# Reworked background projection schedule in the band-attention phase: store-ahead of one more query/key block, a new staging buffer, multi-item prefetch and group-gated fills

A Trainium2 kernel in Tile, reviewed for correctness before it was run.

## The reference

~~~python
import math
import jax, jax.numpy as jnp
from jax import lax
import numpy as np
D_MODEL = 1024
BATCH = 1
SEQ = 1024
DEPTH = 1
CHUNK = 64
A_HEADS = 8
A_DK = 128
A_DV = 128
A_CONV = 4
A_W = A_HEADS * A_DV
B_HEADS = 16
B_DH = 64
B_W = B_HEADS * B_DH
B_PREV_CHUNKS = 8
B_MAX_REL = 256
B_REL_SIZE = CHUNK - 1 + B_MAX_REL + 1
D_FF = 2816
FFN_CONV = 3
N_BRANCHES = 2
IN_SPLITS = (3 * A_W, 4 * A_W, 4 * A_W + A_HEADS, 4 * A_W + 2 * A_HEADS,
             4 * A_W + 2 * A_HEADS + B_W, 4 * A_W + 2 * A_HEADS + 2 * B_W,
             4 * A_W + 2 * A_HEADS + 3 * B_W)
IN_COLS = 4 * A_W + 2 * A_HEADS + 3 * B_W + N_BRANCHES * D_MODEL
DEEPNORM_ALPHA = (2.0 * DEPTH) ** 0.25
DEEPNORM_BETA = (8.0 * DEPTH) ** -0.25
LN_EPS = 1e-5
RMS_EPS = 1e-6
L2_EPS = 1e-6
NEG_INF = -1e30
kernel_name = "hybrid_deltanet_bandattn_convffn_deepnorm_adaln"
def layernorm(x, g, b):
    xf = x.astype(jnp.float32)
    mu = jnp.mean(xf, axis=-1, keepdims=True)
    var = jnp.mean(jnp.square(xf - mu), axis=-1, keepdims=True)
    y = (xf - mu) * lax.rsqrt(var + LN_EPS) * g.astype(jnp.float32) + b.astype(jnp.float32)
    return y.astype(x.dtype)
def causal_dwconv(x, w):
    k_width, ch = w.shape
    return lax.conv_general_dilated(
        x, w[:, None, :].astype(x.dtype), window_strides=(1,), padding=[(k_width - 1, 0)],
        dimension_numbers=("NWC", "WIO", "NWC"), feature_group_count=ch)
def l2norm(x):
    return x * lax.rsqrt(jnp.sum(jnp.square(x), axis=-1, keepdims=True) + L2_EPS)
def chunk_gated_delta_rule(q, k, v, g, beta):
    b_, s_, h_, dk = q.shape
    dv = v.shape[-1]
    n_chunks = s_ // CHUNK
    def to_chunks(t):
        return t.reshape(b_, n_chunks, CHUNK, h_, -1).transpose(0, 1, 3, 2, 4)
    q, k, v = to_chunks(q), to_chunks(k), to_chunks(v)
    g = g.reshape(b_, n_chunks, CHUNK, h_).transpose(0, 1, 3, 2)
    beta = beta.reshape(b_, n_chunks, CHUNK, h_).transpose(0, 1, 3, 2)
    g = jnp.cumsum(g, axis=-1)
    causal = jnp.tril(jnp.ones((CHUNK, CHUNK), dtype=bool))
    strict = jnp.tril(jnp.ones((CHUNK, CHUNK), dtype=bool), k=-1)
    diff = g[..., :, None] - g[..., None, :]
    decay = jnp.where(causal, jnp.exp(jnp.where(causal, diff, 0.0)), 0.0)
    k_beta = k * beta[..., None]
    v_beta = v * beta[..., None]
    a_low = jnp.where(strict, jnp.einsum("bnhid,bnhjd->bnhij", k_beta, k) * decay, 0.0)
    eye = jnp.eye(CHUNK, dtype=jnp.float32)
    rhs = jnp.concatenate([v_beta, k_beta * jnp.exp(g)[..., None]], axis=-1)
    sol = lax.linalg.triangular_solve(a_low + eye, rhs, left_side=True, lower=True,
                                      unit_diagonal=True)
    u = sol[..., :dv]
    w = sol[..., dv:]
    qk = jnp.where(causal, jnp.einsum("bnhid,bnhjd->bnhij", q, k) * decay, 0.0)
    def step(state, inp):
        q_n, k_n, u_n, w_n, qk_n, g_n = inp
        v_new = u_n - jnp.einsum("bhck,bhkv->bhcv", w_n, state)
        o_n = (jnp.einsum("bhck,bhkv->bhcv", q_n * jnp.exp(g_n)[..., None], state)
               + jnp.einsum("bhij,bhjv->bhiv", qk_n, v_new))
        g_last = g_n[..., -1]
        k_dec = k_n * jnp.exp(g_last[..., None] - g_n)[..., None]
        state = state * jnp.exp(g_last)[..., None, None] + jnp.einsum("bhck,bhcv->bhkv", k_dec, v_new)
        return state, o_n
    xs = tuple(jnp.moveaxis(t, 1, 0) for t in (q, k, u, w, qk, g))
    state0 = jnp.zeros((b_, h_, dk, dv), jnp.float32)
    _, o = lax.scan(step, state0, xs)
    return o.transpose(1, 0, 3, 2, 4).reshape(b_, s_, h_, dv)
def gated_deltanet(qkv, z, beta_raw, a_raw, conv_w, a_log, dt_bias, norm_w):
    b_, s_, _ = qkv.shape
    qkv = jax.nn.silu(causal_dwconv(qkv, conv_w))
    q, k, v = jnp.split(qkv.astype(jnp.float32), 3, axis=-1)
    q = l2norm(q.reshape(b_, s_, A_HEADS, A_DK)) * (A_DK ** -0.5)
    k = l2norm(k.reshape(b_, s_, A_HEADS, A_DK))
    v = v.reshape(b_, s_, A_HEADS, A_DV)
    beta = jax.nn.sigmoid(beta_raw.astype(jnp.float32))
    g = -jnp.exp(a_log.astype(jnp.float32)) * jax.nn.softplus(
        a_raw.astype(jnp.float32) + dt_bias.astype(jnp.float32))
    o = chunk_gated_delta_rule(q, k, v, g, beta)
    o = o * lax.rsqrt(jnp.mean(jnp.square(o), axis=-1, keepdims=True) + RMS_EPS)
    o = o * norm_w.astype(jnp.float32) * jax.nn.silu(z.astype(jnp.float32).reshape(b_, s_, A_HEADS, A_DV))
    return o.reshape(b_, s_, A_W).astype(qkv.dtype)
def chunk_band_attention(q, k, v, rel_bias):
    b_, s_, h_, dh = q.shape
    n_chunks = s_ // CHUNK
    pad = B_PREV_CHUNKS * CHUNK
    band = (B_PREV_CHUNKS + 1) * CHUNK
    k_pad = jnp.pad(k, ((0, 0), (pad, 0), (0, 0), (0, 0)))
    v_pad = jnp.pad(v, ((0, 0), (pad, 0), (0, 0), (0, 0)))
    qi = np.arange(CHUNK)[:, None]
    kj = np.arange(band)[None, :]
    dist = pad + qi - kj
    idx = np.clip(dist, -(CHUNK - 1), B_MAX_REL) + (CHUNK - 1)
    bias = rel_bias.astype(jnp.float32)[:, idx]
    key_chunk = jnp.arange(band) // CHUNK
    scale = dh ** -0.5
    def one_chunk(n):
        q_n = lax.dynamic_slice_in_dim(q, n * CHUNK, CHUNK, axis=1)
        k_n = lax.dynamic_slice_in_dim(k_pad, n * CHUNK, band, axis=1)
        v_n = lax.dynamic_slice_in_dim(v_pad, n * CHUNK, band, axis=1)
        valid = (n - B_PREV_CHUNKS + key_chunk) >= 0
        s = jnp.einsum("bqhd,bkhd->bhqk", q_n, k_n).astype(jnp.float32) * scale + bias
        s = jnp.where(valid, s, NEG_INF)
        p = jax.nn.softmax(s, axis=-1).astype(v.dtype)
        return jnp.einsum("bhqk,bkhd->bqhd", p, v_n)
    out = lax.map(one_chunk, jnp.arange(n_chunks))
    return out.transpose(1, 0, 2, 3, 4).reshape(b_, s_, h_ * dh)
def setup_inputs(seed: int = 0) -> dict:
    key = jax.random.key(seed)
    ks = jax.random.split(key, 24)
    def nrm(k, shape, scale):
        return jax.random.normal(k, shape, jnp.float32) * scale
    L = DEPTH
    x = nrm(ks[0], (BATCH, SEQ, D_MODEL), 1.0)
    c = nrm(ks[1], (BATCH, D_MODEL), 1.0)
    w_ada = nrm(ks[2], (L, D_MODEL, 6 * D_MODEL), D_MODEL ** -0.5)
    b_ada = nrm(ks[3], (L, 6 * D_MODEL), 0.02)
    w_in = nrm(ks[4], (L, D_MODEL, IN_COLS), D_MODEL ** -0.5)
    b_gate = nrm(ks[5], (L, N_BRANCHES * D_MODEL), 0.1)
    conv_a = nrm(ks[6], (L, A_CONV, 3 * A_W), A_CONV ** -0.5)
    a_log = jnp.log(jax.random.uniform(ks[7], (L, A_HEADS), jnp.float32, minval=1.0, maxval=16.0))
    dt = jnp.exp(jax.random.uniform(ks[8], (L, A_HEADS), jnp.float32,
                                    minval=math.log(1e-3), maxval=math.log(1e-1)))
    dt_bias = dt + jnp.log(-jnp.expm1(-dt))
    norm_a = 1.0 + nrm(ks[9], (L, A_DV), 0.05)
    rel_bias = nrm(ks[10], (L, B_HEADS, B_REL_SIZE), 0.2)
    w_branch_a = nrm(ks[11], (L, A_W, D_MODEL), A_W ** -0.5)
    w_branch_b = nrm(ks[12], (L, B_W, D_MODEL), B_W ** -0.5)
    w_o = nrm(ks[13], (L, D_MODEL, D_MODEL), DEEPNORM_BETA * D_MODEL ** -0.5)
    ln1_g = 1.0 + nrm(ks[14], (L, D_MODEL), 0.05)
    ln1_b = nrm(ks[15], (L, D_MODEL), 0.02)
    w_up = nrm(ks[16], (L, D_MODEL, 2 * D_FF), D_MODEL ** -0.5)
    conv_ffn = nrm(ks[17], (L, FFN_CONV, 2 * D_FF), FFN_CONV ** -0.5)
    b_conv_ffn = nrm(ks[18], (L, 2 * D_FF), 0.02)
    w_down = nrm(ks[19], (L, D_FF, D_MODEL), DEEPNORM_BETA * D_FF ** -0.5)
    ln2_g = 1.0 + nrm(ks[20], (L, D_MODEL), 0.05)
    ln2_b = nrm(ks[21], (L, D_MODEL), 0.02)
    return {"x": x, "c": c, "w_ada": w_ada, "b_ada": b_ada, "w_in": w_in, "b_gate": b_gate,
            "conv_a": conv_a, "a_log": a_log, "dt_bias": dt_bias, "norm_a": norm_a,
            "rel_bias": rel_bias, "w_branch_a": w_branch_a, "w_branch_b": w_branch_b, "w_o": w_o,
            "ln1_g": ln1_g, "ln1_b": ln1_b, "w_up": w_up, "conv_ffn": conv_ffn,
            "b_conv_ffn": b_conv_ffn, "w_down": w_down, "ln2_g": ln2_g, "ln2_b": ln2_b}
def reference(x, c, w_ada, b_ada, w_in, b_gate, conv_a, a_log, dt_bias, norm_a, rel_bias,
              w_branch_a, w_branch_b, w_o, ln1_g, ln1_b, w_up, conv_ffn, b_conv_ffn, w_down,
              ln2_g, ln2_b):
    b_, s_, d_ = x.shape
    c_act = jax.nn.silu(c)
    for l in range(DEPTH):
        mod = (c_act @ w_ada[l] + b_ada[l])[:, None, :]
        shift_t, scale_t, gate_t, shift_f, scale_f, gate_f = jnp.split(mod, 6, axis=-1)
        h = x * (1.0 + scale_t) + shift_t
        proj = h @ w_in[l]
        qkv_a, z_a, beta_raw, a_raw, q_b, k_b, v_b, gates = jnp.split(proj, IN_SPLITS, axis=-1)
        o_a = gated_deltanet(qkv_a, z_a, beta_raw, a_raw, conv_a[l], a_log[l], dt_bias[l], norm_a[l])
        o_b = chunk_band_attention(q_b.reshape(b_, s_, B_HEADS, B_DH),
                                   k_b.reshape(b_, s_, B_HEADS, B_DH),
                                   v_b.reshape(b_, s_, B_HEADS, B_DH), rel_bias[l])
        gate_a, gate_b = jnp.split(jax.nn.sigmoid(gates + b_gate[l]), N_BRANCHES, axis=-1)
        merged = gate_a * (o_a @ w_branch_a[l]) + gate_b * (o_b @ w_branch_b[l])
        mix = merged @ w_o[l]
        x = layernorm(DEEPNORM_ALPHA * x + gate_t * mix, ln1_g[l], ln1_b[l])
        h = x * (1.0 + scale_f) + shift_f
        u = causal_dwconv(h @ w_up[l], conv_ffn[l]) + b_conv_ffn[l]
        u_gate, u_val = jnp.split(u, 2, axis=-1)
        ffn = (jax.nn.silu(u_gate) * u_val) @ w_down[l]
        x = layernorm(DEEPNORM_ALPHA * x + gate_f * ffn, ln2_g[l], ln2_b[l])
    return x
_drawn_inputs = setup_inputs
def setup_inputs(seed=0):
    import zlib
    import numpy as np
    out = dict(_drawn_inputs(seed))
    spreads = {}
    factors = {'b_ada': 3.365,
     'b_gate': 8.0,
     'norm_a': 6.548,
     'rel_bias': 8.0,
     'ln1_b': 2.762,
     'b_conv_ffn': 8.0,
     'ln2_b': 2.756}
    for name, (base, spread) in spreads.items():
        noise = np.random.default_rng([zlib.crc32(name.encode()), seed]).standard_normal(out[name].shape)
        drawn = base * np.exp(spread * noise) if base else spread * noise
        out[name] = __import__('jax').numpy.asarray(drawn.astype(out[name].dtype))
    for name, factor in factors.items():
        out[name] = (out[name] * factor).astype(out[name].dtype)
    return out
~~~

## The kernel before

This version passed the check below.

Parts that the change does not touch are left out, as marked.

~~~python
import math
from contextlib import ExitStack, contextmanager, nullcontext
import concourse.bass as bass
import concourse.tile as tile
from concourse import mybir
from concourse.masks import make_identity
from concourse._compat import with_exitstack
F32 = mybir.dt.float32
F32R = mybir.dt.float32r
AF = mybir.ActivationFunctionType
ALU = mybir.AluOpType
AX = mybir.AxisListType
PSUM = bass.MemoryType.PSUM
DRAM = bass.MemoryType.DRAM
P = 128
S = 1024
D = 1024
NK = 8
NT = 8
HA = 8
HB = 16
ALPHA = 2.0 ** 0.25
LN_EPS = 1e-5
RMS_EPS = 1e-6
L2_EPS = 1e-6
NEG = -1e30
PF = 0
PC = 2000
NB = {}
RB = 3
WB = 3
LAG0 = 2
PTR = 0
G0 = 3
HM = 3
GA = (3, 2, 2, 2, 2, 2, 1)
INV0, INV00, INVS, OUT0, OUTS, TAIL0 = 38,180,14,14,8,10
WA, WB0 = 9, 10
EP = (4,12)
OL = (1,3,5)
PO = ((1, 5, 2, 3, 7, 6, 4), (1, 5, 2, 3, 7, 6, 4))
ED = ((4,0),(5,0),(5,1),(6,0))
MS = 6
LP = (2, 10, 5, 6, 14)
FILL = (120, 124, 123, 121, 110, 128, 150, 110)
SHARE = (0.17, 0.28, 0.33, 0.22)
TS = (0,1,2)
PL = (0,1,2,3)
XM = (0,2,4,6,7)
XP = (0,2)
_T, _E0, _E1 = ([f"{n}{i}" for i in range(m)] for n, m in (("T", 4), ("A", 7), ("B", 7)))
def _at(group, step_, n, first=0):
    return tuple((group, first + step_ * i) for i in range(n))
OB = (*_T, *_E0[0::2], *_E1[0:4], *_at("GO", 1024, 4))
MA = (_E1[5], _E1[6], _E0[1], _E0[3], _E0[5], "GT", "SA", "SB")
AT = {
    "wa": (*_E1[0:6], _T[2], _T[3]), "xj": tuple(_E0[2:7]), "h32": (_E1[6], "SA"), "wab": (_E0[0],),
    "acc0": _at("G", 256, 2, 2048), "acc1": _at("G", 512, 2), "v0": _at("G", 128, 4, 2816), "rab": _at("G", 0, 1, 3328), "abt": _at("G", 0, 1, 1024),
    "bb": _at("G", 0, 1, 3456), "mc": _at("G", 2, 4, 3472), "work": ("FT",),
    "tri": _at("C", 0, 1), "tt0": _at("C", 0, 1, 256),
    "hbg": _at("C", 0, 1, 512), "beta": _at("C", 0, 1, 528), "gc": _at("C", 0, 1, 592),
    "eg": _at("C", 0, 1, 656), "al": _at("C", 0, 1, 720), "dtb": _at("C", 0, 1, 728),
    "one": _at("C", 0, 1, 736),
    "tmp": tuple(_T), "dT": _at("G", 0, 1), "fa": _at("G", 0, 1, 1024), "dd": _at("G", 0, 1, 2048),
    "xt": _at("G", 0, 1, 3072), "zd": _at("G", 0, 1, 3584),
    "ft": _at("F", 256, 2), "pr": _at("F", 256, 2, 512), "gt": _at("GG", 512, 2),
    "vn": _at("V", 128, 3), "sn": _at("V", 128, 3, 384), "jk": _at("V", 0, 1, 768),
    **{n: (_E0[i], _E1[i]) for i, n in enumerate(("y0", "y1", "am", "at", "kd", "vs", "sz"))},
    "smss": _at("SM", 16, 2), "smtail": _at("SM", 4, 2, 32),
    **{"sm" + n: _at("SM", 8, 2, 40 + 16 * i)
       for i, n in enumerate(("egl", "kss", "rk", "bk", "bkk", "nbe", "eq", "so", "ro"))},
    "v": (*_T, _E1[5], _E1[6]), "qh": (_E0[0], _E0[4]), "ql": (_E0[1], _E0[5]), "kh": (_E0[2], "GT"),
    "kl": (_E0[3], "SB"), "ob": (_E0[6],), "ph": (_E1[0], _E1[2]), "pl": (_E1[1], _E1[3]),
    "phx": _at("X", 512, 2), "plx": _at("X", 512, 2, 256),
    "bt": _at("GA", 640, 2), "sb": (*_at("GA", 640, 4, 1280), ("FA", 384), ("SE", 0)),
    "ot": (("GA", 3840), ("FA", 0)), "mx": _at("FA", 4, 8, 256),
    "gb": _at("GB", 512, 2), "macc": _at("M", 0, 1),
    "st": _at("ST", 12, 2), "mv": _at("ST", 4, 4, 36), "gtb": (_E1[0],),
    "r": (_E1[3], ("GL", 0)), "x1": _at("GL", 1024, 2, 1024),
    "h2": _at("GL", 0, 1, 3072),
    "t2": ("T0", "T1", "T2", "T3"), "t3": ("A0", "A2", "A4", "A6"), "t4": ("B5", "B6", "A1", "A3"),
    "t2f": (*_at("TE", 512, 2), *_at("TO", 512, 2)),
    "t3f": (*_at("UE", 512, 2), *_at("UO", 512, 2)),
    "wop": ("W3", "W4", "W5", "W6", "W7", "W8", "FT", "B4", "SA"),
    "wop0": ("W3", "W4", "W5", "W6", "W7", "W8", "SA"), "wr": ("W0", "W1", "W2", "GT"),
    "ws": _at("S", 512, 2), "u": _at("U", 512, 2), "cc": ("B0", "B1", "B2"),
    "yy": ("B3", ("GF", 0), ("GF", 1024)), "c5": _at("GF", 512, 2, 2048), "u2": _at("GF", 512, 2, 3072),
    "dop": ("A0", "A2", "A4", "A6", "T0", "T1", "T2", "T3", "W3", "W4", "W5", "W6", "W7", "W8", "FT", "B4",
            *_at("L", 1024, 8)),
    "dwr": ("W0", "W1", "W2", "B5", "B6"), "dgr": (*_at("GR", 512, 2), *_at("GS", 512, 2)),
    "gfb": ("B2",), "gb2": ("B0", "B1"), "gb1": ("SA", "B3"), "sq": ("A1", "A3"),
    "acc": _at("ACC", 1024, 8), "xr": _at("XR", 1024, 4),
}
RINGS = {"d": (0, 1, 2), "c": (3, 4), "m": (5, 6), "i": (7,), "px": (3,), "pm": (4,),
# ... lines 95 to 98 left out
class Pool:
    def __init__(self, pool, bufs):
        self.pool, self.bufs, self.count = pool, bufs, {}
    def tile(self, shape, dtype, *, tag, name, bufs=None):
        n = bufs or self.bufs
        i = self.count.get(tag, 0)
        self.count[tag] = i + 1
        return self.pool.tile(shape, dtype, tag=f"{tag}_{i % n}", name=name, bufs=1)
@contextmanager
def open_pool(tc, name, bufs=1, **kw):
    with tc.tile_pool(name=name, bufs=1, reuse_waits="tile", **kw) as p:
        yield Pool(p, bufs)
@with_exitstack
def hybrid_layer(
# ... lines 113 to 117 left out
):
    nc = tc.nc
    PE, DVE, ACT, POOL, SP = nc.tensor, nc.vector, nc.scalar, nc.gpsimd, nc.sync
    dbg = dbg or {}
    def pool(name, **kw):
        return open_pool(tc, name, **kw)
    def dump(key, src):
        if key in dbg:
            SP.dma_start(dbg[key], src)
    def f(ap):
        return ap.bitcast(F32)
# ... lines 129 to 138 left out
    def split(h, l, src, he, le):
        if he is ACT or isinstance(he, Chain):
            he.copy(h, src)
        else:
            he.tensor_copy(h, src)
        return le.tensor_tensor(l, src, f(h), ALU.subtract).ins
    def load_split(h, l, src, he, le, a=1):
        raw = W.tile([P, 1024], F32, tag="raw", bufs=RB, name=nm("raw"))
        SP.dma_start(raw.rearrange("p (a b) -> p a b", a=a) if a > 1 else raw, src)
        split(h, l, raw, he, le)
    def kview(w, c0, n):
        return w[:, c0:c0 + n].rearrange("(k p) n -> p k n", p=P)
# ... lines 151 to 156 left out
    oa_d = scr.tile([NK, P, S], F32, tag="oa_d", name="oa_d")
    ob_d = scr.tile([NK, P, S], F32, tag="ob_d", name="ob_d")
    x1_d = scr.tile([NT, P, D], F32, tag="x1_d", name="x1_d")
    rel_d = scr.tile([HB, P, 768], F32, tag="rel_d", name="rel_d")
    mod_d = scr.tile([1, 4 * D], F32, tag="mod_d", name="mod_d")
    gcum_d = scr.tile([HA, S], F32, tag="gcum_d", name="gcum_d")
    qk_d = scr.tile([2 * NK, P, S], F32, tag="qk_d", name="qk_d")
    gates_d = scr.tile([2 * NK, P, S], F32, tag="gates_d", name="gates_d")
    ident = cst.tile([P, P], F32, tag="ident", name="ident")
    make_identity(nc, ident)
    mhalf = cst.tile([P, 2 * NT], F32, tag="mhalf", name="mhalf")
    POOL.memset(mhalf, -0.5)
    ones = cst.tile([P, P], F32, tag="ones", name="ones")
    DVE.memset(ones, 1.0)
    VO = {"c": 0, "b_ada": 8, "b_gate": 56, "b_ffn": 72, "conv_a": 116, "norm": 212,
          "ln1g": 213, "ln1b": 221, "conv_f": 229}
    vt = cst.tile([P, 361], F32, tag="vt", name="vt")
    def col(key, i):
        return vt[:, VO[key] + i:VO[key] + i + 1]
    uid = [0]
    def nm(s):
        uid[0] += 1
        return f"{s}_{uid[0]}"
    W = ctx.enter_context(pool("W"))
    hpool = ctx.enter_context(pool("hT"))
    hh = hpool.tile([P, NK, S], F32R, tag="hh", name="hh")
    hl = hpool.tile([P, NK, S], F32R, tag="hl", name="hl")
    slots = ctx.enter_context(pool("slots"))
    banks = ctx.enter_context(tc.tile_pool(name="ps", bufs=1, reuse_waits="tile", space=PSUM))
    turn, groups = {}, {}
    def group(key, slot, n, dtype=F32):
        if slot in ("hh", "hl"):
            groups[key] = hpool.tile([P, n], dtype, tag=slot, name=nm(slot))
        else:
            groups[key] = place(slot, [P, n], dtype, slot)
    def place(at, shape, dtype, name):
        if isinstance(at, str):
            if at[0] == "W":
                i = int(at[1:])
                return W.pool.tile(shape, dtype, tag=f"{('raw', 'wh', 'wl')[i // 3]}_{i % 3}", name=nm(name), bufs=1)
            return slots.tile(shape, dtype, tag=at, name=nm(name))
        v = groups[at[0]][:, at[1]:at[1] + math.prod(shape[1:])]
        if len(shape) == 3:
            v = v.rearrange("p (a b) -> p a b", a=shape[1])
        elif len(shape) == 4:
            v = v.rearrange("p (a b c) -> p a b c", a=shape[1], b=shape[2])
        return v
    def step(ring, seq):
        i = turn.get(ring, 0)
        turn[ring] = i + 1
        return seq[i % len(seq)]
    def ring(key, shape, dtype=F32):
        return place(step(key, AT[key]), shape, dtype, key)
    def pbank(name, ring_):
        b = step("ps_" + ring_, RINGS[ring_])
        return banks.tile([P, 512], F32, tag=f"b{b}", name=name, bufs=1)
# ... lines 213 to 216 left out
    def wblock(src, a, he=ACT, le=POOL):
        wh = W.tile([P, 1024], F32R, tag="wh", bufs=WB, name=nm("wh"))
        wl = W.tile([P, 1024], F32R, tag="wl", bufs=WB, name=nm("wl"))
        load_split(wh, wl, src, he, le, a)
        return (wh.rearrange("p (a b) -> p a b", a=a), wl.rearrange("p (a b) -> p a b", a=a))
    def mm_fm(ps, w, rh, rl, n, ks=range(NK)):
        wh, wl = w
        for k in ks:
            for a, r in ((wh, rh), (wh, rl), (wl, rh)):
                i = PE.matmul(ps, a[:, k, :], r[k][:, 512 * n:512 * n + 512],
                              start=(k == 0 and a is wh and r is rh),
                              stop=(k == NK - 1 and a is wl))
        return i
    hhk = [hh[:, k, :] for k in range(NK)]
# ... lines 231 to 244 left out
    csil = cst.tile([P, NK], F32, tag="csil", name="csil")
# ... lines 246 to 261 left out
    GC = 7 * D + 2 * HA
# ... lines 263 to 308 left out
    LEAD, LAG = 2, LAG0
# ... lines 310 to 323 left out
    for j in range(NK):
# ... lines 325 to 331 left out
        for n in range(2):
            N = slice(512 * n, 512 * n + 512)
# ... lines 334 to 360 left out
    for n in range(2):
        N = slice(512 * n, 512 * n + 512)
# ... lines 363 to 420 left out
    B = [slice(32 * i, 32 * i + 32) for i in range(4)]
# ... lines 422 to 427 left out
    def sm(name, n=NT):
        return ring("sm" + name, [P, n])
    def rsq(v, key, n=NT):
        r_ = sm("r" + key, n)
        POOL.tensor_tensor(r_, v, mhalf[:, 0:n], ALU.pow)
# ... lines 433 to 530 left out
    def blocks_out(h, c):
        am, mm = c["am"], c["mm"]
        fa_d = scr.tile([4, NT, 32, 32], F32, tag="fa_d", bufs=2, name=nm("fa_d"))
# ... lines 534 to 543 left out
    def scores(h, c, g):
        G = slice(4 * g, 4 * g + 4)
# ... lines 546 to 686 left out
    def stage_chain(h, c):
# ... lines 688 to 690 left out
        for t in range(NT):
            if t:
                pks = mtile(nm("pks"), "c")
                lane.matmul(pks[:, 0:P], kT[:, t, :], st_, start=True, stop=True)
                DVE.scalar_tensor_tensor(vs[:, t, :], pks[:, 0:P], c["nbe"][:, t:t + 1],
                                         vs[:, t, :], ALU.mult, ALU.add)
                yield
            pv = mtile(nm("pvn"), "c")
            lane.matmul(pv[:, 0:P], am[:, t, :], vs[:, t, :], start=True, stop=True)
            vn = ring("vn", [P, P])
            ACT.copy(vn, pv[:, 0:P])
            yield
            if t < NT - 1:
                pu = mtile(nm("pu"), "c")
                lane.matmul(pu[:, 0:P], kd[:, t, :], vn, start=True, stop=True)
                sn = ring("sn", [P, P])
                if t == 0:
# ... lines 708 to 711 left out
            po = mtile(nm("po"), "c")
            lane.matmul(po[:, 0:P], at[:, t, :], vn, start=True, stop=(t == 0))
            if t:
                lane.matmul(po[:, 0:P], qT[:, t, :], st_, start=False, stop=True)
            ACT.copy(at[:, t, :], po[:, 0:P])
            sumsq(so[:, t:t + 1], po[:, 0:P], po[:, 0:P])
            st_ = sn
# ... lines 719 to 742 left out
    def qk_block(i):
        def use(n, N, ps):
            gt_ = ring("gt", [P, 512])
            ACT.copy(gt_, ps)
            SP.dma_start(qk_d[i][:, N], gt_)
        return halves("pqk", Q0 + i * P, use)
    def gate_block(j):
        if isinstance(j, tuple):
            return qk_block(j[0])
        def use(n, N, ps):
            gt_ = ring("gt", [P, 512])
            ACT.activation(gt_, ps, AF.Tanh, bias=hbg[:, j:j + 1], scale=0.5)
            SP.dma_start(gates_d[j][:, N], gt_)
        return halves("pgt", GC + j * P, use, pend.pop("g", None))
    def mod_rows(cb):
        C = slice(2 * D + 512 * cb, 2 * D + 512 * cb + 512)
        acc = ring("gt", [P, 512])
        for k0 in range(0, NK, 2):
            rv = W.tile([P, 2, 512], F32, tag="raw", bufs=RB, name=nm("raw"))
# ... lines 762 to 769 left out
        pr_ = mtile(nm("pmod"), "i")
        lane.matmul(pr_, ones, acc, start=True, stop=True)
        row = ring("gt", [P, 512])[0:1, :]
        SP.dma_start(row, b_ada[:, C])
# ... lines 774 to 780 left out
    def wave(stream, offset):
        with tc.high_priority(offset=offset):
            return next(stream, "end") != "end"
    run(gate_block(0))
    run(feed(0, G0, ()))
    lane.pinned = True
    older = None
    for h in range(HA - 1):
        fill, done = feed(h + 1, GA[h], (h, HA - 1)[:1 + (h == HM)]), 0
        total = 4 * 48 + 48 * GA[h] + 32 + 4
        if older is None:
            waves = []
        else:
# ... lines 794 to 801 left out
        for stream, at_ in waves:
            while done < at_:
                done += next(fill, total)
            wave(stream, PC)
        while wave(chain, PC):
            pass
        if older is not None:
            while wave(older, PC):
                pass
        run(fill)
        older = stage_out(h, cs[h])
    oah, oal = hh, hl
    oahk = [oah[:, k, :] for k in range(NK)]
    oalk = [oal[:, k, :] for k in range(NK)]
    hslot = {"qh": Q0, "kh": Q0 + D}
    qk, vts, ma = {}, {}, {}
    def load_w(src):
        return lambda: wblock(kview(*src, P), NK)
    def stored(i):
        return i in EP + LP
    def qk_side(p, key):
        i = (key == "kh") * NK + p
        def load():
            if not stored(i):
                return wblock(kview(w_in2, Q0 + i * P, P), NK)
            raw = W.tile([P, S], F32, tag="raw", bufs=RB, name=nm("raw"))
            SP.dma_start(raw, qk_d[i])
            return raw
        def body(w):
            hi, lo = (ring(key[0] + s_, [P, S], F32R) for s_ in "hl")
            qk.setdefault(p, {}).update({key[0] + "h": hi, key[0] + "l": lo})
            for n in range(2):
                N = slice(512 * n, 512 * n + 512)
                if stored(i):
                    ps = w[:, N]
                else:
                    ps = pbank(nm("pqk"), "qkv")
                    yield from project(ps, w, n)
                if key == "qh":
                    ACT.activation(hi[:, N], ps, AF.Copy, scale=0.125)
                    DVE.scalar_tensor_tensor(lo[:, N], ps, 0.125, f(hi[:, N]), ALU.mult, ALU.subtract)
                else:
                    ACT.copy(hi[:, N], ps)
                    DVE.tensor_tensor(lo[:, N], ps, f(hi[:, N]), ALU.subtract)
        return load, body
    def qk_late(i):
        def body(w):
            raw = W.tile([P, S], F32, tag="raw", bufs=RB, name=nm("raw"))
            for n in range(2):
                N = slice(512 * n, 512 * n + 512)
                ps = pbank(nm("pqk"), "qkv")
                yield from project(ps, w, n)
                ACT.copy(raw[:, N], ps)
                SP.dma_start(qk_d[i][:, N], raw[:, N])
        return lambda: wblock(kview(w_in2, Q0 + i * P, P), NK), body
    def v_proj(g):
        def load():
            return [wblock(w_in2[4 * P * i:4 * P * i + 4 * P,
                                 Q0 + 2 * D + 256 * g:Q0 + 2 * D + 256 * g + 256].rearrange(
                                     "(k p) n -> p k n", p=P), 4) for i in range(2)]
        def body(w):
            for t in range(NT):
                ps = pbank(nm("pv"), "qkv")
                for k in range(NK):
                    wh, wl = w[k // 4]
                    for r, a in ((hh, wh), (hh, wl), (hl, wh)):
                        lane.matmul(ps[:, 0:256], r[:, k, t * P:t * P + P], a[:, k % 4, :],
                                    start=(k == 0 and r is hh and a is wh),
                                    stop=(k == NK - 1 and r is hl))
                        yield 0.52
                if t == 0:
                    for q in range(2):
                        vts[2 * g + q] = [ring("v", [P, 4, 2, P], F32R) for _ in range(2)]
                for q in range(2):
                    dst = vts[2 * g + q][t // 4][:, t % 4]
                    src = ps[:, P * q:P * q + P].rearrange("p (e d) -> p e d", e=2)
                    ACT.copy(dst[:, :, 0:64], src)
                    DVE.tensor_tensor(dst[:, :, 64:P], src, f(dst[:, :, 0:64]), ALU.subtract)
        return load, body
    def branch_a_in():
        def body(_):
            for k in range(NK):
                load_split(oahk[k], oalk[k], oa_d[k], ACT, POOL if k in OL else DVE)
            yield 0
        return lambda: None, body
    def branch_a(j):
        def body(w):
            ma[j] = place(MA[j], [P, S], F32, "ma")
            for n in range(2):
                N = slice(512 * n, 512 * n + 512)
                ps = pbank(nm("pbr"), "a")
                yield from project(ps, w, n)
                gt_ = ma[j][:, N]
                SP.dma_start(gt_, gates_d[j][:, N])
                DVE.scalar_tensor_tensor(gt_, gt_, 1.0, ps, ALU.add, ALU.mult)
            for k in {5: (0, 1), 6: (2, 3, 4), 7: (5, 6, 7)}.get(j, ()):
                load_split(obh[k], obl[k], ob_d[k], ACT, DVE)
        return lambda: wblock(kview(wbr[0], j * P, P), NK), body
    def fills(items):
        nxt = items[0][0]()
        for i, (_, body) in enumerate(items):
            w, nxt = nxt, items[i + 1][0]() if i + 1 < len(items) else None
            yield from body(w)
    class Pair:
        def __init__(self, p):
            self.p = p
            self.bt = []
            for e in range(2):
                bt = ring("bt", [P, 640])
                src = rel_d[2 * p + e].rearrange("r s -> (r s)")[127:127 + 767 * P].rearrange("(p s) -> p s", p=P)
                for c in (slice(384, 640), slice(0, 384)):
                    SP.dma_start(bt[:, c], src[:, c])
                POOL.memset(bt[0:64, 576:640], NEG)
                POOL.memset(bt[64:128, 0:64], NEG)
                self.bt.append(bt)
            self.ob = None
    spare = list(range(len(AT["sb"])))
    class Group:
        def __init__(self, pair, t0):
            self.pair, self.ts = pair, (t0, t0 + 1)
            self.sb, self.slot = {}, {}
            blocks = [(j, t) for j in range(max(0, t0 - 4), t0 + 2) for t in self.ts if t - 4 <= j <= t]
            self.js = sorted(set(j for j, _ in blocks), key=lambda j: -sum(1 for b in blocks if b[0] == j))
            blocks.sort(key=lambda b: (-self.js.index(b[0]), b[1]))
            self.blocks, self.pieces = blocks, [None, None]
        def spans(self):
# ... lines 928 to 934 left out
        def score(self, t, n, nb, i):
            x = qk[self.pair.p]
            cw, c0, j0 = n // nb, 640 - n, max(0, t - 4)
            if i == 0:
                for e in range(2):
                    self.slot[e, t] = spare.pop(0)
                    self.sb[e, t] = (place(AT["sb"][self.slot[e, t]], [P, 640], F32, "sb"), ring("mx", [P, 4]))
            ps = [pbank(nm("ps"), "s") for _ in range(2)]
            for a, b in (("qh", "kh"), ("ql", "kh"), ("qh", "kl")):
                for e in range(2):
                    E = slice(64 * e, 64 * e + 64)
                    lane.matmul(ps[e][:, 0:cw], x[a][E, t * P:t * P + P],
                                x[b][E, j0 * P + i * cw:j0 * P + (i + 1) * cw],
                                start=(a == "qh" and b == "kh"), stop=(b == "kl"))
            for e in range(2):
                sb, mx = self.sb[e, t]
                DVE.tensor_tensor_reduce(
                    sb[:, i * cw:(i + 1) * cw], ps[e][:, 0:cw],
                    self.pair.bt[e][:, c0 + i * cw:c0 + (i + 1) * cw], -1.0,
                    3.0e38 if i == 0 else mx[:, 0:1], ALU.add, ALU.min, mx[:, i:i + 1])
            if i == nb - 1:
                for e in range(2):
                    sb, mx = self.sb[e, t]
                    ACT.activation(sb[:, 0:n], sb[:, 0:n], AF.Exp, bias=mx[:, nb - 1:nb], scale=-1.0,
                                   accum_out=mx[:, 2:3])
                    DVE.reciprocal(mx[:, 3:4], mx[:, 2:3])
                    POOL.tensor_scalar(sb[:, 0:n], sb[:, 0:n], mx[:, 3:4], 0.0, ALU.mult, ALU.add)
        def turns(self, e):
            return [lambda b0=b0: self.turn(e, b0) for b0 in range(0, len(self.blocks), 4)]
        def turn(self, e, b0):
            bl = self.blocks[b0:b0 + 4]
            if b0 == 0:
                self.pieces[e] = [[ring("ph", [P, 8, P], F32R), ring("pl", [P, 8, P], F32R)]]
                if len(self.blocks) > 8:
                    self.pieces[e].append([ring("phx", [P, 2, P], F32R), ring("plx", [P, 2, P], F32R)])
            pp = pbank(nm("pp"), "pt").rearrange("p (b q) -> p b q", b=4)[:, 0:len(bl), :]
            for i, (j, t) in enumerate(bl):
                o = (j - max(0, t - 4)) * P
                lane.transpose(pp[:, i, :], self.sb[e, t][0][:, o:o + P], ident)
            ph, pl = self.pieces[e][b0 // 8]
            B = slice(b0 % 8, b0 % 8 + len(bl))
            ACT.copy(ph[:, B, :], pp)
            DVE.tensor_tensor(pl[:, B, :], pp, f(ph[:, B, :]), ALU.subtract)
            if b0 + 4 >= len(self.blocks):
                spare.extend(self.slot[e, t] for t in self.ts)
        def output(self, e):
            pair, js, t0 = self.pair, self.js, self.ts[0]
            if pair.ob is None:
                pair.ob = ring("ob", [P, S])
            po = pbank(nm("po"), "po")
            for ji, j in enumerate(js):
                idx = [i for i, b in enumerate(self.blocks) if b[0] == j]
                q0 = (self.blocks[idx[0]][1] - t0) * P
                n = len(idx) * P
                o = idx[0] % 8
                pm = [v[:, o:o + len(idx), :].rearrange("p b q -> p (b q)") for v in self.pieces[e][idx[0] // 8]]
                w = vts[pair.p][j // 4][:, j % 4, e, :]
                for pi in ((0, 1), (1, 0))[ji == len(js) - 1]:
                    m = 64 if pi else P
                    lane.matmul(po[0:m, q0:q0 + n], w[:, 0:m], pm[pi], start=(ji == 0 and pi == 0),
                                stop=(ji == len(js) - 1 and pi == 0))
            a0, b0 = 64 * e, 64 - 64 * e
            tmp = ring("ot", [P, 256])
            N = slice(P * t0, P * t0 + 256)
            ACT.copy(tmp[a0:a0 + 64, :], po[b0:b0 + 64, 0:256])
            DVE.tensor_tensor(pair.ob[a0:a0 + 64, N], po[a0:a0 + 64, 0:256], tmp[a0:a0 + 64, :], ALU.add)
            if e == 1 and t0 % 4 == 2:
                H = slice(P * t0 - 256, P * t0 + 256)
                SP.dma_start(ob_d[pair.p][:, H], pair.ob[:, H])
                if "ob" in dbg:
                    SP.dma_start(dbg["ob"][pair.p * P:pair.p * P + P, H], pair.ob[:, H])
    items = []
    for p in (0, 1):
        items += [qk_side(p, "qh"), qk_side(p, "kh")] + ([v_proj(0)] if p == 0 else [])
    items += [qk_late(i) for i in LP[0:3]]
    items += [qk_side(2, "qh"), qk_side(2, "kh"), v_proj(1), qk_side(3, "qh"), qk_side(3, "kh"), qk_late(LP[3]),
              qk_side(4, "qh"), qk_side(4, "kh"), v_proj(2), qk_side(5, "qh"), qk_side(5, "kh"), qk_late(LP[4]),
              qk_side(6, "qh"), qk_side(6, "kh"), v_proj(3), qk_side(7, "qh"), qk_side(7, "kh"), branch_a_in()]
    items += [branch_a(j) for j in range(NK)]
    fill, done = fills(items), 0
    def fill_to(x):
        nonlocal done
        while done < x:
            done += next(fill, 1e9)
    h, total = HA - 1, 4 * 48 + 100
    waves = [(older, OUT0 + OUTS * i) for i in range(3)]
    inv, chain, last = stage_inverse(h, cs[h]), stage_chain(h, cs[h]), stage_out(h, cs[h])
    waves += [(inv, INV0 + INVS * i) for i in range(4)]
    c0 = INV0 + 4 * INVS
    waves += [(chain, c0 + (total - TAIL0 - c0) * p / pos[-1]) for p in pos]
    for stream, at_ in waves:
        fill_to(at_)
        wave(stream, PC)
    group("GA", "G", 4096)
    group("FA", "FT", 1024)
    for stream in (older, chain):
        while wave(stream, PC):
            pass
    fill_to(total)
    group("X", _E1[4], 1024, F32R)
    group("SE", "SA", 1024)
    pairs = [Pair(0)]
    now = Group(pairs[0], 0)
    wave(last, PC)
    for s_ in now.scores():
        s_()
        wave(last, PC)
    while wave(last, PC):
        pass
    done, owed = 0, None
    for g in range(4 * NK):
        p, q = divmod(g, 4)
        seq, then = [], None
        T = [now.turns(e) for e in range(2)]
        if g + 1 < 4 * NK:
            p1, q1 = divmod(g + 1, 4)
            if q1 == 0:
                pairs.append(Pair(p1))
            then = Group(pairs[p1], 2 * q1)
        sc = then.scores() if then else []
        mid = [T[1][0], lambda: now.output(0), *T[1][1:]]
        half = len(sc) // 2
        def weave(a, b):
            return [x for i in range(max(len(a), len(b))) for x in (*a[i:i + 1], *b[i:i + 1])]
        seq = [T[0][0], *([owed] if owed else []), *weave(sc[:half], T[0][1:]), *weave(sc[half:], mid)]
        start_, part = sum(FILL[:p]) + FILL[p] * sum(SHARE[:q]), FILL[p] * SHARE[q]
        for i, w in enumerate(seq):
            w()
            fill_to(start_ + part * (i + 1) / len(seq))
        owed = lambda now=now: now.output(1)
        now = then
    owed()
    lane.pinned = False
    group("GO", "G", 4096, F32R)
    group("M", _E1[4], 1024)
    group("GB", "FT", 1024)
    group("ST", "ST", 52)
    obh, obl = ([place(o, [P, S], F32R, "ob") for o in OB[i::2]] for i in range(2))
    for _ in fill:
        pass
    wo = []
    mh, ml = (t_.rearrange("p k s -> p (k s)").rearrange("p (t k q) -> p t k q", t=NT, k=NK)
              for t_ in (hh, hl))
    for j in range(NK):
        w = wblock(kview(wbr[1], j * P, P), NK)
        for n in range(2):
            N = slice(512 * n, 512 * n + 512)
            ps = pbank(nm("pbr"), "b")
            mm_fm(ps, w, obh, obl, n)
            gt_ = ring("gb", [P, 512])
            SP.dma_start(gt_, gates_d[NK + j][:, N])
            DVE.scalar_tensor_tensor(gt_, gt_, 1.0, ps, ALU.add, ALU.mult)
            POOL.tensor_tensor(gt_, gt_, ma[j][:, N], ALU.add)
            T4 = slice(4 * n, 4 * n + 4)
            split(mh[:, T4, j, :], ml[:, T4, j, :], gt_.rearrange("p (t q) -> p t q", t=4), ACT, DVE)
            if "merged" in dbg:
                SP.dma_start(dbg["merged"][j * P:j * P + P, N], gt_)
        if j % 2 == 1 or j == NK - 1:
            for k in ([j // 2] if j < NK - 1 else range(3, NK)):
# ... lines 1094 to 1096 left out
                wo.append((a, b))
    def bcast(key, src):
        t_ = ring(key, [P, D])
        SP.dma_start(t_, src.partition_broadcast(P).rearrange("p o n -> p (o n)"))
        return t_
    mark = {}
    def stats(halves):
        st_ = ring("st", [P, 2, 6])
        for i, v in enumerate(halves):
            DVE.bn_stats(st_[:, i, :], v)
        mv = ring("mv", [P, 4])
# ... lines 1108 to 1120 left out
    def mix(t):
        ps = [pbank(nm("pwo"), "wo") for _ in range(2)]
        for n_, k in [(n, k) for n in ((0,), (1,)) for k in range(NK)] if t >= MS else [((0, 1), k) for k in range(NK)]:
            for a, b in ((mh, 0), (mh, 1), (ml, 0)):
                for n in n_:
                    PE.matmul(ps[n], a[:, t, k, :], wo[k][b][:, 512 * n:512 * n + 512],
                              start=(k == 0 and a is mh and b == 0),
                              stop=(k == NK - 1 and a is ml))
        return ps
    ps, nxt = mix(0), mix(1)
    mrow = ring("macc", [P, P])[0:16, :]
    SP.dma_start(mrow, mod_d[:, D:3 * D].rearrange("o (r p) -> (o r) p", p=P))
    pmr = pbank("pmr", "t")
    PE.transpose(pmr[:, 0:16], mrow, ident[0:16, 0:16])
    aff = cst.tile([P, 24], F32, tag="aff", name="aff")
# ... lines 1136 to 1140 left out
    DVE.tensor_tensor(b1f, pmr[:, 0:8], b1f, ALU.add)
    for key, slot in (("TE", "FT"), ("TO", "B4"), ("UE", "B1"), ("UO", "B2")):
        group(key, slot, 1024)
    def features(h32, r, g, act=ACT):
        pn = pbank(nm("pn"), "t")
# ... lines 1146 to 1150 left out
    def first(t, t1, b12, dve):
        for i, part in enumerate((mh, ml)):
            dve.tensor_tensor(t1, t1 if i else b12, f(part[:, t - 4, 0:4]), ALU.subtract)
    def second(b22, t1, dve):
        return dve.tensor_tensor(ring("t2f", [P, 4, P]), b22, t1, ALU.subtract).ins
    def third(h32, dve):
        dve.tensor_tensor(ring("t3f", [P, 4, P]), h32[:, 4:8], h32[:, 0:4], ALU.subtract)
    for t in range(NT):
        if 0 < t < NT - 1:
            nxt = mix(t + 1)
        r = ring("r", [P, D])
        SP.dma_start(r, x2[t * P:t * P + P, :])
        m_ = ring("x1", [P, D])
        for n in range(2):
            N = slice(512 * n, 512 * n + 512)
# ... lines 1166 to 1168 left out
        if t < MS:
            DVE.scalar_tensor_tensor(r, r, ALPHA, m_, ALU.mult, ALU.add)
        norm(r, r, [slice(0, 512), slice(512, 1024)] if t >= MS else [slice(0, 1024)])
        SP.dma_start(x1_d[t], r)
        if t == NT - 1:
# ... lines 1174 to 1181 left out
        if t < NT - 2:
            split(mh[:, t], ml[:, t], h32, ACT if t >= 4 else DVE, DVE)
        ps = nxt
    OPS = {1: ("A11", "B11"), 2: ("A12", "B21"), 3: ("S4", "B22"), 4: ("A22", "T4"),
           5: ("S1", "T1"), 6: ("S2", "T2"), 7: ("S3", "T3")}
    ADD, SUB = ALU.add, ALU.subtract
    NP = 22
    g_d = scr.tile([NP, P, S], F32, tag="g_d", name="g_d")
# ... lines 1190 to 1193 left out
    for n in ("T2", "T3", "T4"):
        tu[n] = [[ring(n.lower(), [P, 2, 512], F32R) for _ in range(2)] for _ in range(2)]
        hb[n] = [[tu[n][v][k // 2][:, k % 2, :] for k in range(4)] for v in range(2)]
    def part(v, T, k0, t0, a):
        return f((mh, ml)[v][:, T + t0:T + t0 + 2, k0 + 2 * a:k0 + 2 * a + 2, :]).rearrange(
            "p t k q -> p k t q")
    def build(n, dve):
        res = []
        for t0, a in ((0, 0), (0, 1), (2, 0), (2, 1)):
            key = {"T3": ("UE", "UO")}.get(n, ("TE", "TO"))[t0 // 2]
            src = groups[key].rearrange("p (t k q) -> p t k q", t=2, k=4)[
                :, :, 2 * a:2 * a + 2].rearrange("p t k q -> p k t q")
            h, l = (tu[n][v][a].rearrange("p k (t q) -> p k t q", q=P)[:, :, t0:t0 + 2] for v in range(2))
            res.append((h, l, src, t0, a))
        if n == "T4":
            for v, op in ((0, SUB), (1, ADD)):
                for _, _, src, t0, a in res:
                    b21 = part(v, 0, 4, t0, a)
                    dve.tensor_tensor(src, *((src, b21) if v else (b21, src)), op)
        return [x[:3] for x in res]
# ... lines 1214 to 1216 left out
    class Up:
        def __init__(self, p):
            self.p, self.done, self.ps, self.op = p, {}, {}, {}
            self.g, self.v = (ring("wr", [P, NK, P]) for _ in range(2))
            for t_, m in ((self.g, 0), (self.v, 1)):
                SP.dma_start(t_, kview(w_up2, (m * NP + p) * P, P))
            self.s = None
        def sums(self, two, dve=DVE):
            if self.s is None:
                self.s = ring("ws", [P, 4, P])
                dve.tensor_tensor(self.s, self.v[:, 0:4], self.v[:, 4:8], ADD)
                self.two = False
            if two and not self.two:
                dve.tensor_tensor(self.s, self.s, self.g[:, 0:4], SUB)
# ... lines 1231 to 1282 left out
        def total(self):
            if hasattr(self, "u") and hasattr(self, "y"):
                self.t = ring("u2", [P, 512])
                DVE.tensor_tensor(self.t, self.y, self.u, ADD)
                for fn in self.done.values():
                    fn()
        def later(self, key, fn):
            if hasattr(self, "t"):
                fn()
# ... lines 1292 to 1385 left out
    class Row:
        def __init__(self, p, h):
# ... lines 1388 to 1393 left out
            split(*self.w, raw_w, ACT, DVE)
        def add(self, i, ps, ns, first=False, last=False):
            for u, v in ((0, 0), (0, 1), (1, 0)):
                for n in ns:
# ... lines 1398 to 1400 left out
    HEAD, TAIL = ((2, 2), (4, 1)), (4, 8)
# ... lines 1402 to 1485 left out
_INS = ['x', 'c', 'w_ada', 'b_ada', 'w_in', 'b_gate', 'conv_a', 'a_log', 'dt_bias', 'norm_a',
        'rel_bias', 'w_branch_a', 'w_branch_b', 'w_o', 'ln1_g', 'ln1_b', 'w_up', 'conv_ffn',
        'b_conv_ffn', 'w_down', 'ln2_g', 'ln2_b']
_OUTS = [((1, 1024, 1024), 'float32')]
def kernel(**inputs):
# ... lines 1491 to 1498 left out
    for name in _INS:
        a = _np.ascontiguousarray(inputs[name])
        arrays[f"in_{name}_dram"] = a
        args.append(nc.dram_tensor(f"in_{name}_dram", a.shape, _mybir.dt.from_np(a.dtype), kind="ExternalInput").ap())
    for i, (shape, dtype) in enumerate(_OUTS):
        dt = _mybir.dt.from_np(_np.dtype(dtype))
        args.append(nc.dram_tensor(f"out_{i}_dram", shape, dt, kind="ExternalOutput").ap())
# ... lines 1506 to 1511 left out
~~~

## The change

The change moves one more query projection (block 7) into the set computed early and parked in `qk_d`, and reorders the fill list so that projections spread evenly over the attention groups. Late blocks are staged through a 256-column strip in the spare part of `SE`, which leaves the `raw` ring to the loads. `fills` now prefetches past items that have no matmul work, so the next weight block is always in flight. Each item also carries the attention group it must wait for, so a buffer is not claimed before its old readers have been issued.

~~~diff
--- before.py
+++ after.py
@@ -40,10 +40,10 @@
 OL = (1,3,5)
 PO = ((1, 5, 2, 3, 7, 6, 4), (1, 5, 2, 3, 7, 6, 4))
 ED = ((4,0),(5,0),(5,1),(6,0))
 MS = 6
-LP = (2, 10, 5, 6, 14)
-FILL = (120, 124, 123, 121, 110, 128, 150, 110)
+LP = (2, 10, 5, 6, 14, 7)
+FILL = (120, 124, 123, 121, 123, 121, 107, 110)
 SHARE = (0.17, 0.28, 0.33, 0.22)
 TS = (0,1,2)
 PL = (0,1,2,3)
 XM = (0,2,4,6,7)
@@ -71,9 +71,9 @@
        for i, n in enumerate(("egl", "kss", "rk", "bk", "bkk", "nbe", "eq", "so", "ro"))},
     "v": (*_T, _E1[5], _E1[6]), "qh": (_E0[0], _E0[4]), "ql": (_E0[1], _E0[5]), "kh": (_E0[2], "GT"),
     "kl": (_E0[3], "SB"), "ob": (_E0[6],), "ph": (_E1[0], _E1[2]), "pl": (_E1[1], _E1[3]),
     "phx": _at("X", 512, 2), "plx": _at("X", 512, 2, 256),
-    "bt": _at("GA", 640, 2), "sb": (*_at("GA", 640, 4, 1280), ("FA", 384), ("SE", 0)),
+    "bt": _at("GA", 640, 2), "sb": (*_at("GA", 640, 4, 1280), ("FA", 384), ("SE", 0)), "lq": (("SE", 640),),
     "ot": (("GA", 3840), ("FA", 0)), "mx": _at("FA", 4, 8, 256),
     "gb": _at("GB", 512, 2), "macc": _at("M", 0, 1),
     "st": _at("ST", 12, 2), "mv": _at("ST", 4, 4, 36), "gtb": (_E1[0],),
     "r": (_E1[3], ("GL", 0)), "x1": _at("GL", 1024, 2, 1024),
@@ -845,15 +845,15 @@
                     DVE.tensor_tensor(lo[:, N], ps, f(hi[:, N]), ALU.subtract)
         return load, body
     def qk_late(i):
         def body(w):
-            raw = W.tile([P, S], F32, tag="raw", bufs=RB, name=nm("raw"))
             for n in range(2):
-                N = slice(512 * n, 512 * n + 512)
                 ps = pbank(nm("pqk"), "qkv")
                 yield from project(ps, w, n)
-                ACT.copy(raw[:, N], ps)
-                SP.dma_start(qk_d[i][:, N], raw[:, N])
+                for c in (0, 256):
+                    part = ring("lq", [P, 256])
+                    ACT.copy(part, ps[:, c:c + 256])
+                    SP.dma_start(qk_d[i][:, 512 * n + c:512 * n + c + 256], part)
         return lambda: wblock(kview(w_in2, Q0 + i * P, P), NK), body
     def v_proj(g):
         def load():
             return [wblock(w_in2[4 * P * i:4 * P * i + 4 * P,
@@ -896,13 +896,26 @@
                 DVE.scalar_tensor_tensor(gt_, gt_, 1.0, ps, ALU.add, ALU.mult)
             for k in {5: (0, 1), 6: (2, 3, 4), 7: (5, 6, 7)}.get(j, ()):
                 load_split(obh[k], obl[k], ob_d[k], ACT, DVE)
         return lambda: wblock(kview(wbr[0], j * P, P), NK), body
+    group_no = [-1]
     def fills(items):
-        nxt = items[0][0]()
-        for i, (_, body) in enumerate(items):
-            w, nxt = nxt, items[i + 1][0]() if i + 1 < len(items) else None
-            yield from body(w)
+        ws = {}
+        def load(i):
+            while i < len(items) and i not in ws:
+                ws[i] = items[i][0]()
+                if items[i][2]:
+                    return
+                i += 1
+            while i in ws and not items[i][2]:
+                i += 1
+        load(0)
+        for i, (_, body, units, after) in enumerate(items):
+            if units:
+                load(i + 1)
+            while group_no[0] < after:
+                yield None
+            yield from body(ws.pop(i))
     class Pair:
         def __init__(self, p):
             self.p = p
             self.bt = []
@@ -1002,21 +1015,28 @@
                 H = slice(P * t0 - 256, P * t0 + 256)
                 SP.dma_start(ob_d[pair.p][:, H], pair.ob[:, H])
                 if "ob" in dbg:
                     SP.dma_start(dbg["ob"][pair.p * P:pair.p * P + P, H], pair.ob[:, H])
-    items = []
-    for p in (0, 1):
-        items += [qk_side(p, "qh"), qk_side(p, "kh")] + ([v_proj(0)] if p == 0 else [])
-    items += [qk_late(i) for i in LP[0:3]]
-    items += [qk_side(2, "qh"), qk_side(2, "kh"), v_proj(1), qk_side(3, "qh"), qk_side(3, "kh"), qk_late(LP[3]),
-              qk_side(4, "qh"), qk_side(4, "kh"), v_proj(2), qk_side(5, "qh"), qk_side(5, "kh"), qk_late(LP[4]),
-              qk_side(6, "qh"), qk_side(6, "kh"), v_proj(3), qk_side(7, "qh"), qk_side(7, "kh"), branch_a_in()]
-    items += [branch_a(j) for j in range(NK)]
+    def side(p, key):
+        return (*qk_side(p, key), not stored((key == "kh") * NK + p), 4 * p - 5 if p > 1 else -1)
+    def both(p):
+        return [side(p, "qh"), side(p, "kh")]
+    def late(i):
+        return [(*qk_late(i), True, -1)]
+    def vals(g):
+        return [(*v_proj(g), True, 8 * g - 4 if g else -1)]
+    items = [*both(0), *vals(0), *both(1), *late(2), *late(10), *both(2), *late(5), *vals(1), *both(3), *both(4),
+             *late(6), *vals(2), side(5, "kh"), side(5, "qh"), *late(14), *both(6), *late(7), *vals(3),
+             side(7, "kh"), side(7, "qh"), (*branch_a_in(), False, -1)]
+    items += [(*branch_a(j), True, a) for j, a in enumerate((25, 25, 27, 27, 31, 31, 32, 31))]
     fill, done = fills(items), 0
     def fill_to(x):
         nonlocal done
         while done < x:
-            done += next(fill, 1e9)
+            u = next(fill, 1e9)
+            if u is None:
+                return
+            done += u
     h, total = HA - 1, 4 * 48 + 100
     waves = [(older, OUT0 + OUTS * i) for i in range(3)]
     inv, chain, last = stage_inverse(h, cs[h]), stage_chain(h, cs[h]), stage_out(h, cs[h])
     waves += [(inv, INV0 + INVS * i) for i in range(4)]
@@ -1056,15 +1076,19 @@
         half = len(sc) // 2
         def weave(a, b):
             return [x for i in range(max(len(a), len(b))) for x in (*a[i:i + 1], *b[i:i + 1])]
         seq = [T[0][0], *([owed] if owed else []), *weave(sc[:half], T[0][1:]), *weave(sc[half:], mid)]
+        group_no[0] = g - 1
         start_, part = sum(FILL[:p]) + FILL[p] * sum(SHARE[:q]), FILL[p] * SHARE[q]
         for i, w in enumerate(seq):
             w()
+            if i == (owed is not None):
+                group_no[0] = g
             fill_to(start_ + part * (i + 1) / len(seq))
         owed = lambda now=now: now.output(1)
         now = then
     owed()
+    group_no[0] = 4 * NK
     lane.pinned = False
     group("GO", "G", 4096, F32R)
     group("M", _E1[4], 1024)
     group("GB", "FT", 1024)
~~~

## The check

The check is the build for the chip, then a run in the instruction-level simulator with its race detector on. The run must end, and the outputs must be finite and agree with the reference within bounds. The ways it can end:

A. it passes
B. a data race: two accesses to the same memory (SBUF, PSUM or DRAM) that nothing orders, a PSUM bank conflict among them
C. a semaphore race: a wait that different increments can meet, or an increment or clear that is not ordered with a wait and can change what the wait sees
D. deadlock or hang: instructions wait on each other for ever, whether the build finds the cycle, the simulator stops, or the run times out
E. NaN or inf turns up in an output or on the way
F. wrong values: finite, but they differ from the reference by more than the check allows
G. a read of memory that was never written or still holds another tile's data, or an access out of bounds
H. the build refuses the kernel: no space, an operand or instruction that the hardware rules do not allow, or a check of the builder such as low-precision accumulation
I. the chip stops the program with an error

## The review, before the run

**Parked blocks in `qk_d` (least trusted).** `qk_late(i)` writes `qk_d[i]` in its body. `qk_side` reads it in its load with `SP.dma_start(raw, qk_d[i])`. Dependencies follow code order, so the body must be traced before the load.

The new `fills` calls `load(i + 1)` before `yield from body(ws.pop(i))`. `load` continues through every item whose units flag is false and stops after the first unit item.

The list begins: 0 qh0, 1 kh0, 2 v0, 3 qh1, 4 kh1, 5 late2, 6 late10, 7 qh2, 8 kh2, 9 late5. Blocks 2 and 10 are stored, so items 7 and 8 have no units.

- At item 6, `load(7)` runs first. It traces the read of `qk_d[2]`, which is safe because item 5 has finished.
- It then traces the read of `qk_d[10]` for item 8, and then the weights of item 9.
- Only afterwards does item 6's body trace the four writes per block into `qk_d[10]`.

The read therefore precedes its only writer. The tracker sees a write after a read and holds the write back, so this is ordered and is not a race.

An earlier writer is ruled out. The gate stage runs 1 + `G0` + sum(`GA`) = 1 + 3 + 14 = 18 blocks, which fits 16 gates plus the two `EP` blocks 4 and 12. Block 10 is not among them.

The same pattern recurs at late14 (item 19): `load(20)` reads `qk_d[6]`, which is fine, and then `qk_d[14]`, which is unwritten. The old loader fetched one item ahead: kh2 was loaded at the start of qh2, after late10.

The DMA thus reads DRAM that was never written, which the simulator holds as NaN. `ACT.copy(hi[:, N], ps)` would carry it into pair 2's keys. Whether the report names the unwritten read or the NaN is the remaining doubt.

**Other stored loads.** qh4 and kh4 come from `EP`. qh5 is loaded at kh5, after late5. qh7 is loaded at kh7, after late7. All are safe.

**`lq` staging.** `("SE", 640)` with 256 columns covers 640..895 of 1024; the score slot covers 0..639. There is no overlap. The first use comes after 24 matmuls of late2. `fill_to(total)` stops about one unit into late2 (4·48 + 192·0.52 = 291.84 against 292), so `group("SE", ...)` exists by then. One slot serialises copy and store but forms no cycle.

**`raw`, `wh`, `wl` rings.** At most two stored loads plus one weight block are pending, which is three `raw` tiles for `RB = 3`. Their readers are traced before the next load. A late block plus the two blocks of `v_proj` needs three `wh`/`wl` pairs for `WB = 3`. No slot cycle.

**Gates.**
- qh/kh wait for 4p-5; pair p-2's last scores are traced one iteration earlier.
- `v_proj(g)` waits for 8g-4, exactly when the last `output(1)` of the slot's old pair has been traced.
- `MA` slots: B5/B6 are free after group 24 starts, A1/A3 at 27, A5/GT/SB at 31, and SA at 32.

`fill_to` returns on `None`, and the final drain runs with `group_no` at 32, so no loop hangs.

**Deadlines.**
- v1 ends near 242.8 of 244, before group 8.
- qh3/kh3 end at 338.8 of 339.9, before iteration 11.
- v2 ends at 486.7 of 488, and v3 at 730.5 of 732.
- `FILL` sums to 949 and projection work ends near 779, so branch_a(5), which needs `obh`, starts only in the final drain.

**PSUM and numerics.** Bank rings and accumulation flags are unchanged. Staging copies fp32 exactly, and every late block writes all 1024 columns.

Chances: A 0.04, B 0.02, C 0.01, D 0.04, E 0.34, F 0.03, G 0.49, H 0.02, I 0.01.

Forecast: G

## The result

The version produced NaN or inf.

~~~text
NonfiniteError: qk_d_66 has 131072 nan elements, 100%
~~~

## The repair

A later version passed the same check. Against the failing version:

~~~diff
--- before.py
+++ after.py
@@ -838,28 +838,32 @@
                     ps = pbank(nm("pqk"), "qkv")
                     yield from project(ps, w, n)
                 if key == "qh":
                     ACT.activation(hi[:, N], ps, AF.Copy, scale=0.125)
                     DVE.scalar_tensor_tensor(lo[:, N], ps, 0.125, f(hi[:, N]), ALU.mult, ALU.subtract)
                 else:
                     ACT.copy(hi[:, N], ps)
                     DVE.tensor_tensor(lo[:, N], ps, f(hi[:, N]), ALU.subtract)
         return load, body
-    def qk_late(i):
-        def body(w):
-            for n in range(2):
+    def late(i):
+        own = {}
+        def load():
+            own["w"] = wblock(kview(w_in2, Q0 + i * P, P), NK)
+        def half(n):
+            def body(_):
                 ps = pbank(nm("pqk"), "qkv")
-                yield from project(ps, w, n)
+                yield from project(ps, own["w"], n)
                 for c in (0, 256):
                     part = ring("lq", [P, 256])
                     ACT.copy(part, ps[:, c:c + 256])
                     SP.dma_start(qk_d[i][:, 512 * n + c:512 * n + c + 256], part)
-        return lambda: wblock(kview(w_in2, Q0 + i * P, P), NK), body
+            return body
+        return [(load, half(0), True, -1), (lambda: None, half(1), True, -1)]
     def v_proj(g):
         def load():
             return [wblock(w_in2[4 * P * i:4 * P * i + 4 * P,
                                  Q0 + 2 * D + 256 * g:Q0 + 2 * D + 256 * g + 256].rearrange(
                                      "(k p) n -> p k n", p=P), 4) for i in range(2)]
         def body(w):
             for t in range(NT):
                 ps = pbank(nm("pv"), "qkv")
                 for k in range(NK):
@@ -1014,24 +1018,23 @@
             if e == 1 and t0 % 4 == 2:
                 H = slice(P * t0 - 256, P * t0 + 256)
                 SP.dma_start(ob_d[pair.p][:, H], pair.ob[:, H])
                 if "ob" in dbg:
                     SP.dma_start(dbg["ob"][pair.p * P:pair.p * P + P, H], pair.ob[:, H])
     def side(p, key):
         return (*qk_side(p, key), not stored((key == "kh") * NK + p), 4 * p - 5 if p > 1 else -1)
     def both(p):
         return [side(p, "qh"), side(p, "kh")]
-    def late(i):
-        return [(*qk_late(i), True, -1)]
     def vals(g):
         return [(*v_proj(g), True, 8 * g - 4 if g else -1)]
-    items = [*both(0), *vals(0), *both(1), *late(2), *late(10), *both(2), *late(5), *vals(1), *both(3), *both(4),
-             *late(6), *vals(2), side(5, "kh"), side(5, "qh"), *late(14), *both(6), *late(7), *vals(3),
+    l5, l7 = late(5), late(7)
+    items = [*both(0), *vals(0), *both(1), *late(2), *late(10), l5[0], *both(2), l5[1], *vals(1), *both(3), *both(4),
+             *late(6), *vals(2), side(5, "kh"), side(5, "qh"), *late(14), l7[0], *both(6), l7[1], *vals(3),
              side(7, "kh"), side(7, "qh"), (*branch_a_in(), False, -1)]
     items += [(*branch_a(j), True, a) for j, a in enumerate((25, 25, 27, 27, 31, 31, 32, 31))]
     fill, done = fills(items), 0
     def fill_to(x):
         nonlocal done
         while done < x:
             u = next(fill, 1e9)
             if u is None:
                 return
~~~

## Why

The fault is the new prefetch loop in `fills`. The new order of `items` exposes block 10 to it; at block 14 the old order, `qk_late(LP[4])` directly before pair 6, would have been exposed too. A block in `LP` is written by one item's body and read by another item's load. Nothing in `fills` keeps the load behind that body.

`load` now walks on through items with no matmul work:

`ws[i] = items[i][0]()`
`if items[i][2]:`
`return`

It is called before the current item's body: `load(i + 1)`, then `yield from body(ws.pop(i))`.

Count the list from zero. `*both(0), *vals(0), *both(1)` are items 0 to 4. `*late(2)` is 5, `*late(10)` is 6, `*both(2)` are 7 and 8, and `*late(5)` is 9. Blocks 2 and 10 are in `LP`, so items 7 and 8 have a false units flag.

At item 6 the loop calls `load(7)`. Item 7's load traces the read of `qk_d[2]`, which item 5 has already written. The flag is false, so item 8's load traces `SP.dma_start(raw, qk_d[i])` with `i` = 10. Item 9's load fetches weights, and its true flag ends the walk.

Only then does item 6's body trace the writes to `qk_d[10]`. Dependencies follow code order, so the read waits for no writer. The late write is held behind the read, which makes the order fixed and rules out a race.

At that read the DRAM block had never been written, and the simulator fills such memory with NaN. One block is `[P, S]`, 128 × 1024 = 131072 elements, which is the count in `qk_d_66 has 131072 nan elements, 100%`. The message names `qk_d` itself, so the NaN was caught in the DRAM block.

The same pattern stands again at `*late(14), *both(6)`. Item 19 is `late(14)`. Its `load(20)` reads `qk_d[6]`, which is written, and then `qk_d[14]`, which is not.

In the old kernel `fills` loaded exactly one item ahead. `kh` of pair 2 was loaded when `qh` of pair 2 began, after the body of late block 10. The same held for block 14.

The repair splits each late block into two items and moves one half between the writer and its readers: `*late(10), l5[0], *both(2), l5[1]` and `*late(14), l7[0], *both(6), l7[1]`. The second half of block 10 now prefetches only `l5[0]`, whose true flag stops the walk. The loads of pair 2 are traced at the start of `l5[0]`, after both halves of block 10. Pair 6 works the same way with `l7[0]`.

This cures the order; it does not silence the check. The later version passed.

Keeping the weights in `own` and the no-op load of the second half are what let one block be split. Splitting blocks 2, 6, 10 and 14 follows from the shared helper and is not needed to cure the fault. Folding `qk_late` into `late` is tidying.

The message does not say whether block 10 or block 14 was read. Block 10 comes first in code order. Its 100% over exactly one block fits either. The suffix `_66` is not explained by anything shown.

## On a chip

It would do harm: by the order in the code, the load always precedes the store, so the keys of pairs 2 and 6 would be built from whatever the DRAM scratch held, giving wrong attention unless that happened to be the right data, with no error expected. This rests on the code. Nothing shown says what such scratch holds on a chip, and this version was not run on one.

## The review in hindsight

The review found the cause and chose another letter. The deciding step was tracing the new `load` at one boundary: "It then traces the read of `qk_d[10]` for item 8" and "Only afterwards does item 6's body trace the four writes per block". It also found the second place, block 14, and closed off the earlier writer by counting the gate stage.

What missed is the last step, the weighing of two letters. It wrote "The DMA thus reads DRAM that was never written, which the simulator holds as NaN", and then forecast G at 0.49 against E at 0.34. By its own sentence the unwritten block is NaN data. As far as the printed code shows, the bytes belonged to no earlier tile and the access was in bounds. The wording of G does cover a read of never-written memory, and the review named the form of the report as its remaining doubt; its premise of NaN-filled memory pointed to a nonfinite report.

It expected `ACT.copy(hi[:, N], ps)` to carry the NaN onward, while the tool named `qk_d` itself. That difference does not alter the cause.

## What to carry to other kernels

When a prefetch loop learns to look more than one item ahead, list every load that reads what another item's body writes, and check that the writer's body is traced before that load. A dependency tracker that follows code order cannot repair a read placed before its only write; it orders the write after the read. In this simulator, a read of a DRAM block not yet written surfaced as NaN, and the element count in the message matched the shape of one block.
